# A change to a kernel

A Trainium2 kernel in Tile for eight cores. Each change is traced through the code before it is run; then its result is given, and at the end why.

## The inputs

From the reference program:

~~~python
D_MODEL = 1024
BATCH = 1
SEQ = 2048
DEPTH = 1
CHUNK = 64
SUB_CHUNK = 16
N_SUB = CHUNK // SUB_CHUNK
N_MEM = 256
M_HEADS = 4
M_DK = 128
M_DV = 128
M_QK = M_HEADS * M_DK
M_WIDTH = M_HEADS * M_DV
CONV_W = 4
G_HEADS = 4
G_DK = 64
G_DV = 128
G_QK = G_HEADS * G_DK
G_WIDTH = G_HEADS * G_DV
G_RANK = 16
G_TAU = 16.0
MIX_WIDTH = M_WIDTH + G_WIDTH
X_HEADS = 4
X_DH = D_MODEL // X_HEADS
D_FF = 4 * D_MODEL
ALPHA = (2.0 * DEPTH) ** 0.25
BETA = (8.0 * DEPTH) ** -0.25
LN_EPS = 1e-5
IN_SIZES = (M_QK, M_QK, M_WIDTH, M_WIDTH, M_HEADS, M_HEADS, G_QK, G_QK, G_WIDTH, G_WIDTH, G_RANK)
IN_COLS = sum(IN_SIZES)
IN_SPLITS = tuple(int(s) for s in np.cumsum(IN_SIZES)[:-1])
kernel_name = "hymba_mlstm_gla_deepnorm_memxattn"
_first_inputs = setup_float32
_narrow_inputs = setup_float32
~~~

The reference program's inputs, by name, type and shape, before any split over the cores:

~~~text
x: bfloat16 [1, 2048, 1024]
mem: bfloat16 [1, 256, 1024]
ln_in_g: bfloat16 [1024]
ln_in_b: bfloat16 [1024]
w_in: bfloat16 [1, 1024, 3608]
conv_w: bfloat16 [1, 4, 1024]
conv_b: bfloat16 [1, 1024]
m_i_bias: bfloat16 [1, 4]
m_f_bias: bfloat16 [1, 4]
m_norm_g: bfloat16 [1, 512]
g_lr_w: bfloat16 [1, 16, 256]
g_lr_b: bfloat16 [1, 256]
g_norm_g: bfloat16 [1, 512]
w_out: bfloat16 [1, 1024, 1024]
ln1_g: bfloat16 [1, 1024]
ln1_b: bfloat16 [1, 1024]
x_wq: bfloat16 [1, 1024, 1024]
x_wk: bfloat16 [1, 1024, 1024]
x_wv: bfloat16 [1, 1024, 1024]
x_wo: bfloat16 [1, 1024, 1024]
ln2_g: bfloat16 [1, 1024]
ln2_b: bfloat16 [1, 1024]
w_ff1: bfloat16 [1, 1024, 4096]
w_ff2: bfloat16 [1, 4096, 1024]
ln3_g: bfloat16 [1, 1024]
ln3_b: bfloat16 [1, 1024]
~~~

## The kernel

This version passes the check below. Parts that the changes do not touch are left out, as marked.

~~~python
import math
import ml_dtypes
import numpy as np
import concourse.bass as bass
from concourse import mybir
BF = mybir.dt.bfloat16
F32 = mybir.dt.float32
AF = mybir.ActivationFunctionType
OP = mybir.AluOpType
AX = mybir.AxisListType
ALL8 = ("core_a", "core_b", "hbm")
ALPHA = 2.0 ** 0.25
EPS = 1e-5
LEVELS = (64, 32, 16, 8, 4, 2, 1)
FINE = (16, 8, 4, 2, 1, 0)
C_LV = 0
C_PREF = 7 * 128
C_SUF = 8 * 128
C_ONE = 9 * 128
C_ID = 10 * 128
C_CM = 11 * 128
C_SEL = 12 * 128
C_MSK = 16 * 128
C_END = 16 * 128 + 6 * 32
R_HALO = 0
R_NEG = 1
R_BET = 10
R_END = 10 + 72
def input_shard_spec():
    return {
        "x_wk": (None, None, ALL8),
        "x_wv": (None, None, ALL8),
    }
def const_table():
    u = np.arange(128)[:, None]
    t = np.arange(128)[None, :]
# ... lines 37 to 51 left out
    tt = np.arange(32)[None, :]
# ... lines 53 to 58 left out
    return tab.astype(ml_dtypes.bfloat16)
def rank_table():
    tab = np.zeros((8, R_END), np.float32)
    for r in range(8):
        tab[r, R_HALO] = 1.0 if r > 0 else 0.0
        for q in range(8):
            tab[r, R_NEG + q] = 0.0 if q < r else -1e30
            for j in range(8):
                tab[r, R_BET + q * 8 + j] = 1.0 if q < j < r else 0.0
        for j in range(8):
            tab[r, R_BET + 64 + j] = 1.0 if j < r else 0.0
    return tab
def kernel(tc, ins, outs):
    nc = tc.nc
    out = outs[0]
    V, S, G, T = nc.vector, nc.scalar, nc.gpsimd, nc.tensor
    ctab = nc.inline_tensor(const_table(), name="ctab")
    rtab = nc.inline_tensor(rank_table(), name="rtab")
    eye32 = nc.inline_tensor(np.eye(128, dtype=np.float32), name="eye32")
    PS = bass.MemoryType.PSUM
    pid = nc.sync.partition_id()
    groups = [list(range(8))]
    with tc.tile_pool(name="keep", bufs=1) as kp, tc.tile_pool(
        name="wts", bufs=8
    ) as wp, tc.tile_pool(name="ln", bufs=2) as lp, tc.tile_pool(
        name="ps", bufs=8, space=PS
    ) as pp:
        def bank(dtype=F32):
            return pp.tile([128, 512 if dtype == F32 else 1024], dtype, tag="b", name="bk")
        def wtile(src, shape="p a c"):
            t = wp.tile([128, 8, 512], BF, tag="w", name="w")
            nc.sync.dma_start(out=t[:], in_=src.rearrange("(a p) c -> p a c", p=128))
            return t
        def wtile2(src):
            t = wp.tile([128, 4, 1024], BF, tag="w", name="w2")
            nc.sync.dma_start(out=t[:], in_=src.rearrange("(a p) c -> p a c", p=128))
            return t
        cb = kp.tile([128, C_END], BF, name="cb")
        rt = kp.tile([128, R_END], F32, name="rt")
        idf = kp.tile([128, 128], F32, name="idf")
        vT = kp.tile([128, 88], F32, name="vT")
        eps = kp.tile([128, 2], F32, name="eps")
        hT = kp.tile([128, 8, 260], BF, name="hT")
        h1T = kp.tile([128, 8, 256], BF, name="h1T")
        kvall = kp.tile([128, 8, 512], BF, name="kvall")
        scall = kp.tile([128, 8, 10], F32, name="scall")
        ident = cb[:, C_ID : C_ID + 128]
        V.memset(eps[:, 0:1], EPS)
        V.memset(eps[:, 1:2], EPS / (ALPHA * ALPHA))
        def ln_stats(halves, n, epscol):
            st = lp.tile([128, 2, 6], F32, tag="st", name="st")
            for i, hv in enumerate(halves):
                V.bn_stats(st[:n, i, :], hv)
            mv = lp.tile([128, 2], F32, tag="mv", name="mv")
            V.bn_aggr(mv[:n], st[:n].rearrange("p a b -> p (a b)"))
            rs = lp.tile([128, 2], F32, tag="rs", name="rs")
            S.activation(rs[:n, 0:1], mv[:n, 1:2], AF.Ln, bias=eps[:n, epscol : epscol + 1])
            S.activation(rs[:n, 0:1], rs[:n, 0:1], AF.Exp, scale=-0.5)
            V.scalar_tensor_tensor(rs[:n, 1:2], mv[:n, 0:1], -1.0, rs[:n, 0:1], OP.mult, OP.mult)
            return mv, rs
        def ln_to_T(halves, epscol, dst, off, gcol, tt):
            mv, rs = ln_stats(halves, 128, epscol)
            xh = lp.tile([128, 1024], BF, tag="xh", name="xh")
            V.tensor_scalar(xh[:, 0:512], halves[0], mv[:, 0:1], rs[:, 0:1], OP.subtract, OP.mult)
            S.activation(xh[:, 512:1024], halves[1], AF.Identity, bias=rs[:, 1:2], scale=rs[:, 0:1])
            pt = bank(BF)
            for k in range(8):
                T.transpose(pt[:, k * 128 : (k + 1) * 128], xh[:, k * 128 : (k + 1) * 128], ident)
            for k in range(8):
                d = dst[:, k, off + tt * 128 : off + tt * 128 + 128]
                i = pt[:, k * 128 : (k + 1) * 128]
                if k % 2 == 0:
                    V.tensor_scalar(d, i, vT[:, gcol + k : gcol + k + 1], vT[:, gcol + 8 + k : gcol + 9 + k], OP.mult, OP.add)
                else:
                    S.activation(d, i, AF.Identity, bias=vT[:, gcol + 8 + k : gcol + 9 + k], scale=vT[:, gcol + k : gcol + k + 1])
        with tc.tile_pool(name="mix", bufs=1) as mp:
            def share(tag, shape, name, dt=BF):
                return mp.tile(shape, dt, tag=tag, name=name)
            stall = mp.tile([128, 8, 772], BF, name="stall")
            xm = share("xm", [128, 4, 1024], "xm")
            x = xm[:, 0:2]
            mem = xm[:, 2:4]
            xh3 = share("t1", [128, 1024], "xh3")
            xin = ins["x"][0].rearrange("(a p) d -> p a d", p=128)
            xr = ins["x"][0].rearrange("(c r) d -> c r d", c=8)
            S.dma_start(out=mem, in_=ins["mem"][0].rearrange("(a p) d -> p a d", p=128))
            S.dma_start(out=cb[:], in_=ctab[:, :])
            wk = share("t2", [128, 8, 128], "wk")
            wv = share("t3", [128, 8, 128], "wv")
            S.dma_start(out=wk[:], in_=ins["x_wk"][0].rearrange("(a p) c -> p a c", p=128))
            S.dma_start(out=wv[:], in_=ins["x_wv"][0].rearrange("(a p) c -> p a c", p=128))
            nc.sync.dma_start(out=x, in_=xin[:, bass.ds(pid * 2, 2), :])
            nc.sync.dma_start(out=xh3[0:3, :], in_=xr[bass.ds((pid + 7) % 8, 1), 253:256, :].rearrange("c r d -> (c r) d"))
            nc.sync.dma_start(out=rt[:], in_=rtab[bass.ds(pid, 1), :].rearrange("a b -> (a b)").partition_broadcast(128))
            G.dma_start(out=idf[:], in_=eye32[:, :])
            vrow = mp.tile([128, 128], BF, name="vrow")
            G.dma_start(out=vrow[40:48, :], in_=ins["ln_in_g"].rearrange("(k p) -> k p", p=128))
            G.dma_start(out=vrow[48:56, :], in_=ins["ln_in_b"].rearrange("(k p) -> k p", p=128))
            G.dma_start(out=vrow[0:32, :], in_=ins["conv_w"][0].rearrange("j (k p) -> (j k) p", p=128))
            G.dma_start(out=vrow[32:40, :], in_=ins["conv_b"][0].rearrange("(k p) -> k p", p=128))
            for i, nm in enumerate(("ln1_g", "ln1_b", "ln2_g", "ln2_b")):
                G.dma_start(out=vrow[56 + 8 * i : 64 + 8 * i, :], in_=ins[nm][0].rearrange("(k p) -> k p", p=128))
            wi = ins["w_in"][0]
            wg = mp.tile([128, 8, 24], BF, name="wg")
            nc.sync.dma_start(out=wg[:, :, 0:8], in_=wi[:, 2048:2056].rearrange("(a p) c -> p a c", p=128))
            nc.sync.dma_start(out=wg[:, :, 8:24], in_=wi[:, 3592:3608].rearrange("(a p) c -> p a c", p=128))
            gbias = mp.tile([128, 2], BF, name="gbias")
            G.dma_start(out=gbias[0:4, 0:1], in_=ins["m_i_bias"].rearrange("a b -> b a"))
            G.dma_start(out=gbias[32:36, 1:2], in_=ins["m_f_bias"].rearrange("a b -> b a"))
            glw = mp.tile([128, 256], BF, name="glw")
            G.dma_start(out=glw[0:16, :], in_=ins["g_lr_w"][0])
            G.dma_start(out=glw[16:17, :], in_=ins["g_lr_b"][:, :])
            gbc = mp.tile([128, 1024], BF, name="gbc")
            G.dma_start(out=gbc[:, 0:512], in_=ins["m_norm_g"][0].partition_broadcast(128))
            G.dma_start(out=gbc[:, 512:1024], in_=ins["g_norm_g"][0].partition_broadcast(128))
            w_mk = wtile(wi[:, 512:1024])
            w_mv = wtile(wi[:, 1024:1536])
            w_gqk = wtile(wi[:, 2056:2568])
            w_gv = wtile(wi[:, 2568:3080])
            w_mq = wtile(wi[:, 0:512])
            w_mo = wtile(wi[:, 1536:2048])
            w_gg = wtile(wi[:, 3080:3592])
            w_o = [wtile(ins["w_out"][0][:, i * 512 : (i + 1) * 512]) for i in range(2)]
            w_q = [wtile(ins["x_wq"][0][:, i * 512 : (i + 1) * 512]) for i in range(2)]
            w_xo = [wtile(ins["x_wo"][0][:, i * 512 : (i + 1) * 512]) for i in range(2)]
            w_f1 = [wtile(ins["w_ff1"][0][:, i * 512 : (i + 1) * 512]) for i in range(8)]
            w_f2 = [wtile2(ins["w_ff2"][0][i * 512 : (i + 1) * 512, :]) for i in range(8)]
            AT = mp.tile([128, 2, 2, 2, 128], BF, name="AT")
            G.memset(AT[:], 0.0)
            vp = mp.tile([128, 2, 4, 130], BF, name="vp")
            G.memset(vp[:, :, :, 128:130], 1.0)
            Sg = mp.tile([128, 2, 256], BF, name="Sg")
            G.memset(Sg[:], 0.0)
            glrT = mp.tile([128, 256], BF, name="glrT")
            G.memset(glrT[0:32, :], 1.0)
            MXS = mp.tile([128, 256], BF, name="MXS")
            G.memset(MXS[:], 0.0)
            ones4 = mp.tile([128, 256], F32, name="ones4")
            G.memset(ones4[0:4, :], 1.0)
            sel4 = mp.tile([128, 128], F32, name="sel4")
            G.memset(sel4[0:4, :], 1.0)
            S.preload_act_table_set("natural_log_exp_and_others")
            memT = share("t4", [128, 8, 256], "memT")
            for a in range(2):
                pt = bank(BF)
                for k in range(8):
                    T.transpose(pt[:, k * 128 : (k + 1) * 128], mem[:, a, k * 128 : (k + 1) * 128], ident)
                V.tensor_copy(memT[:, :, a * 128 : (a + 1) * 128], pt[:].rearrange("p (k t) -> p k t", k=8))
            kvm = mp.tile([128, 512], BF, name="kvm")
            pk = bank()
            for k in range(8):
                T.matmul(pk[:, 0:256], wk[:, k, :], memT[:, k, :], start=(k == 0), stop=(k == 7))
            pv = bank()
            for a in range(2):
                for k in range(8):
                    T.matmul(pv[:, a * 128 : (a + 1) * 128], memT[:, k, a * 128 : (a + 1) * 128], wv[:, k, :], start=(k == 0), stop=(k == 7))
            V.tensor_copy(kvm[:, 0:256], pk[:, 0:256])
            V.tensor_copy(kvm[:, 256:512], pv[:, 0:256])
            ptv = bank(BF)
            T.transpose(ptv[:, 0:88], vrow[0:88, :], ident[0:88, 0:88])
            V.tensor_copy(vT[:], ptv[:, 0:88])
            diag = share("t5", [128, 32, 128], "diag")
            for i in range(32):
                V.tensor_scalar(diag[:, i, :], ident, vT[:, i : i + 1], None, OP.mult)
            for tt in range(2):
                ln_to_T([x[:, tt, 0:512], x[:, tt, 512:1024]], 0, hT, 4, 40, tt)
            mv3, rs3 = ln_stats([xh3[0:3, 0:512], xh3[0:3, 512:1024]], 3, 0)
            xn3 = lp.tile([128, 1024], BF, tag="xh", name="xn3")
# ... lines 227 to 230 left out
            h3 = mp.tile([128, 8, 4], F32, name="h3")
            p3v = p3[:, 0:32].rearrange("p (k t) -> p k t", t=4)[:, :, 0:3]
            V.tensor_tensor(h3[:, :, 0:3], p3v, vT[:, 40:48].unsqueeze(2).to_broadcast([128, 8, 3]), OP.mult)
            V.tensor_tensor(h3[:, :, 0:3], h3[:, :, 0:3], vT[:, 48:56].unsqueeze(2).to_broadcast([128, 8, 3]), OP.add)
            V.tensor_scalar(hT[:, :, 1:4], h3[:, :, 0:3], rt[:, R_HALO : R_HALO + 1], None, OP.mult)
            with tc.collective(replica_groups=groups, shared_outs=[kvall[:], scall[:], stall[:]], sems=3) as cc:
                inc = cc.remote_dma_broadcast_einops(kvall[:], kvm[:], remote_sem=cc.sems[0], repeat="R p f -> S p R f")
                cc.wait_inc(cc.sems[0], inc, acquire=[kvall[:]])
                pg = bank()
                for k in range(8):
                    T.matmul(pg[0:4, 0:256], wg[:, k, 0:4], hT[:, k, 4:260], start=(k == 0), stop=(k == 7))
                for k in range(8):
                    T.matmul(pg[32:36, 0:256], wg[:, k, 4:8], hT[:, k, 4:260], start=(k == 0), stop=(k == 7))
                for k in range(8):
                    T.matmul(pg[64:80, 0:256], wg[:, k, 8:24], hT[:, k, 4:260], start=(k == 0), stop=(k == 7))
# ... lines 246 to 258 left out
                la = mp.tile([128, 2, 256], BF, name="la")
# ... lines 260 to 264 left out
                bb = mp.tile([128, 256], F32, name="bb")
                ccm = mp.tile([128, 256], F32, name="ccm")
                mm = mp.tile([128, 256], F32, name="mm")
# ... lines 268 to 270 left out
                dg8 = mp.tile([128, 8], F32, name="dg8")
# ... lines 272 to 277 left out
                sc = mp.tile([128, 10], F32, name="sc")
                V.tensor_copy(sc[:, 0:4], pr[:, 0:4])
                V.tensor_copy(sc[:, 6:10], pr[:, 4:8])
                cT = mp.tile([128, 2, 4], F32, name="cT")
                V.tensor_scalar(cT[:].rearrange("p a b -> p (a b)"), pr[:, 8:16], -0.5 * math.log(128.0), None, OP.add)
                kwt = mp.tile([128, 2, 4], F32, name="kwt")
                V.tensor_tensor(kwt[:], cT[:], sc[:, 6:10].unsqueeze(1).to_broadcast([128, 2, 4]), OP.subtract)
                S.activation(kwt[:], kwt[:], AF.Exp)
                E = mp.tile([128, 2, 2, 10, 128], BF, name="E")
                for ct in range(2):
                    for tt in range(2):
# ... lines 289 to 294 left out
                        T.matmul(e2[:, 128:256], lo, cb[:, C_ONE : C_ONE + 128], start=False, stop=True)
                        T.matmul(e0[:], lh, cb[:, 0:512], start=True, stop=True)
                        T.matmul(e1[:], lh, cb[:, 512:1024], start=True, stop=True)
                        if tt == 1:
                            V.tensor_copy(sc[:, 4 + ct : 5 + ct], e2[:, 255:256])
                        S.activation(E[:, ct, tt, 8:10, :].rearrange("p a b -> p (a b)"), e2[:, 0:256], AF.Exp)
                        S.activation(E[:, ct, tt, 0:4, :].rearrange("p a b -> p (a b)"), e0[:], AF.Exp)
                        S.activation(E[:, ct, tt, 4:8, :].rearrange("p a b -> p (a b)"), e1[:], AF.Exp)
                inc = cc.remote_dma_broadcast_einops(scall[:], sc[:], remote_sem=cc.sems[1], repeat="R p f -> S p R f")
                cc.wait_inc(cc.sems[1], inc, acquire=[scall[:]])
                u = share("t6", [128, 8, 260], "u")
                def projT(w, ci, dst, n0, n1, scale=None, act=False):
                    p = bank()
                    for k in range(8):
                        T.matmul(p[:, 0 : n1 - n0], w[:, k, ci * 128 : (ci + 1) * 128], hT[:, k, n0:n1], start=(k == 0), stop=(k == 7))
                    if act:
                        S.activation(dst, p[:, 0 : n1 - n0], AF.Copy, scale=scale or 1.0)
                    elif scale:
                        V.tensor_scalar(dst, p[:, 0 : n1 - n0], scale, None, OP.mult)
                    else:
                        V.tensor_copy(dst, p[:, 0 : n1 - n0])
                def projN(w, tt):
                    p = bank()
                    for k in range(8):
                        T.matmul(p[:], hT[:, k, 4 + tt * 128 : 132 + tt * 128], w[:, k, :], start=(k == 0), stop=(k == 7))
                    return p
                qk = share("t4", [128, 8, 256], "qk")
                def conv(c, dst):
                    p = bank()
                    for j in range(4):
                        T.matmul(p[:, 0:256], diag[:, j * 8 + c, :], u[:, c, 1 + j : 257 + j], start=(j == 0), stop=(j == 3))
                    S.activation(dst, p[:, 0:256], AF.Silu, bias=vT[:, 32 + c : 33 + c])
                for c in range(4):
                    projT(w_mk, c, u[:, 4 + c, 1:260], 1, 260)
                for tt in range(2):
                    p = projN(w_mv, tt)
                    V.tensor_copy(vp[:, tt, :, 0:128], p[:].rearrange("p (h e) -> p h e", h=4))
                for c in range(4):
                    conv(4 + c, qk[:, 4 + c, :])
                qg = mp.tile([128, 2, 256], BF, name="qg")
                kg = mp.tile([128, 2, 256], BF, name="kg")
                for c in range(2):
                    projT(w_gqk, 2 + c, kg[:, c, :], 4, 260)
                gv = mp.tile([128, 2, 512], BF, name="gv")
# ... lines 339 to 341 left out
                st = mp.tile([128, 772], BF, name="stm")
# ... lines 343 to 356 left out
                KS = mp.tile([128, 2, 2, 128], BF, name="KS")
# ... lines 358 to 361 left out
                KSt = mp.tile([128, 2, 2, 128], BF, name="KSt")
# ... lines 363 to 368 left out
                p = bank()
                for ct in range(2):
                    for par in range(2):
                        h = 2 * ct + par
                        for tt in range(2):
                            T.matmul(p[par * 64 : par * 64 + 64, ct * 128 : (ct + 1) * 128], KSt[:, ct, tt, par * 64 : par * 64 + 64], gv[:, tt, h * 128 : (h + 1) * 128], start=(tt == 0), stop=(tt == 1))
                V.tensor_copy(st[:, 516:772], p[:, 0:256])
                inc = cc.remote_dma_broadcast_einops(stall[:], st[:], remote_sem=cc.sems[2], repeat="R p f -> S p R f")
                cc.wait_inc(cc.sems[2], inc, acquire=[stall[:]])
            T1 = mp.tile([128, 9, 6, 8], F32, name="T1")
            scv = scall[:, :, 0:6].rearrange("p j h -> p h j")
            betw = rt[:, R_BET : R_BET + 72].rearrange("p (r j) -> p r j", j=8)
            for r in range(9):
                V.tensor_tensor(T1[:, r], scv, betw[:, r, :].unsqueeze(1).to_broadcast([128, 6, 8]), OP.mult)
            A9 = mp.tile([128, 9, 6], F32, name="A9")
            V.tensor_reduce(A9[:].rearrange("p r h -> p (r h)"), T1[:].rearrange("p r h j -> p (r h) j"), AX.X, OP.add)
            V.tensor_tensor(A9[:, 0:8, 0:4], A9[:, 0:8, 0:4], scall[:, :, 0:4], OP.add)
            V.tensor_tensor(A9[:, 0:8, 0:4], A9[:, 0:8, 0:4], scall[:, :, 6:10], OP.add)
            V.tensor_tensor(A9[:], A9[:], rt[:, R_NEG : R_NEG + 9].unsqueeze(2).to_broadcast([128, 9, 6]), OP.add)
            m0 = mp.tile([128, 6], F32, name="m0")
            V.memset(m0[:], 0.0)
            V.tensor_reduce(m0[:, 0:4], A9[:, :, 0:4].rearrange("p r h -> p h r"), AX.X, OP.max)
            w9 = mp.tile([128, 9, 6], F32, name="w9")
            V.tensor_tensor(w9[:], A9[:], m0[:].unsqueeze(1).to_broadcast([128, 9, 6]), OP.subtract)
            S.activation(w9[:], w9[:], AF.Exp)
            Dw = mp.tile([128, 7, 6, 128], BF, name="Dw")
            for r in range(7):
                for h in range(6):
                    V.tensor_scalar(Dw[:, r, h, :], ident, w9[:, r, h : h + 1], None, OP.mult)
            m0d = mp.tile([128, 4], F32, name="m0d")
            m0c = mp.tile([128, 1], F32, name="m0c")
            V.tensor_tensor(m0d[0:4, :], m0[0:4, 0:4], idf[0:4, 0:4], OP.mult)
            V.reduce_sum(m0c[0:4, :], m0d[0:4, :], AX.X)
            mx = share("sff", [128, 256], "mx", F32)
            V.tensor_scalar(mx[0:4, :], mm[0:4, :], m0c[0:4, 0:1], None, OP.max)
            hi = mp.tile([128, 256], BF, name="hi")
# ... lines 405 to 415 left out
            flo = mp.tile([128, 2, 4], F32, name="flo")
            S.activation(flo[:].rearrange("p a b -> p (a b)"), pn[:, 0:8], AF.Exp)
            W = mp.tile([128, 4, 384], BF, name="W")
            bet = share("t2", [128, 4, 256], "bet")
            for h in range(4):
# ... lines 421 to 423 left out
                T.matmul(p[:, 256:512], sl, MXS[0:96, :], start=True, stop=False, skip_group_check=True)
                T.matmul(p[:, 256:384], ident, cb[:, C_CM : C_CM + 128], start=False, stop=False, skip_group_check=True)
                T.matmul(p[:, 384:512], ident, cb[:, C_CM : C_CM + 128], start=False, stop=True, skip_group_check=True)
                S.activation(bet[:, h, :], p[:, 0:256], AF.Exp, bias=m0[:, h : h + 1], scale=-1.0)
                S.activation(W[:, h, 0:256], p[:, 128:384], AF.Exp, bias=cT[:, 0, h : h + 1], scale=-1.0)
                S.activation(W[:, h, 256:384], p[:, 384:512], AF.Exp, bias=cT[:, 1, h : h + 1], scale=-1.0)
            for c in range(4):
                projT(w_mq, c, u[:, c, 1:260], 1, 260)
            for c in range(2):
                projT(w_gqk, c, qg[:, c, :], 4, 260, scale=0.125)
            for c in range(4):
                conv(c, qk[:, c, :])
            gate = mp.tile([128, 2, 1024], BF, name="gate")
            for tt in range(2):
                p = projN(w_mo, tt)
                S.activation(gate[:, tt, 0:512], p[:], AF.Tanh, scale=0.5)
                p = projN(w_gg, tt)
                S.activation(gate[:, tt, 512:1024], p[:], AF.Silu)
            gm = share("t1", [128, 1024], "gm")
            V.tensor_scalar(gm[:, 0:512], gbc[:, 0:512], 0.5 / ALPHA, None, OP.mult)
            V.tensor_scalar(gm[:, 512:1024], gbc[:, 512:1024], 1.0 / ALPHA, None, OP.mult)
            for tt in range(2):
                V.tensor_scalar(gate[:, tt, 0:512], gate[:, tt, 0:512], 1.0, None, OP.add)
                V.tensor_tensor(gate[:, tt, :], gate[:, tt, :], gm[:], OP.mult)
            qb = share("t3", [128, 4, 256], "qb")
            V.tensor_tensor(qb[:], qk[:, 0:4, :], bet[:], OP.mult)
            SW = mp.tile([128, 4, 384], BF, name="SW")
            for h in range(4):
                p = bank()
                kT = qk[:, 4 + h, :]
                T.matmul(p[:, 0:128], kT[:, 0:128], qk[:, h, 128:256], start=True, stop=True)
                T.matmul(p[:, 128:256], kT[:, 0:128], qk[:, h, 0:128], start=True, stop=True)
                T.matmul(p[:, 256:384], kT[:, 128:256], qk[:, h, 128:256], start=True, stop=True)
                V.tensor_tensor(SW[:, h, :], p[:, 0:384], W[:, h, :], OP.mult)
            QLf = share("t5", [128, 32, 128], "QL")
            QL = QLf[:, 0:28].rearrange("p (i l) s -> p i l s", i=4)
            KLf = share("xm", [128, 4, 1024], "KL")
            KL = KLf[:].rearrange("p a b -> p (a b)")[:, 0:3584].rearrange("p (i l s) -> p i l s", i=4, l=7)
            Ev = E[:].rearrange("p c t l s -> p (c t) l s")
            kgf = kg[:].rearrange("p c (t s) -> p (c t) s", t=2)
            qgf = qg[:].rearrange("p c (t s) -> p (c t) s", t=2)
            V.tensor_tensor(KL, Ev[:, :, 0:7, :], kgf.unsqueeze(2).to_broadcast([128, 4, 7, 128]), OP.mult)
            V.tensor_tensor(QL, Ev[:, :, 0:7, :], qgf.unsqueeze(2).to_broadcast([128, 4, 7, 128]), OP.mult)
            QI = mp.tile([128, 2, 2, 128], BF, name="QI")
            QO = mp.tile([128, 2, 128], BF, name="QO")
            KO = mp.tile([128, 2, 128], BF, name="KO")
# ... lines 470 to 473 left out
            AO = mp.tile([128, 2, 2, 128], BF, name="AO")
            Ad = mp.tile([128, 2, 4, 32], BF, name="Ad")
            for par in range(2):
# ... lines 477 to 500 left out
                tmp = mp.tile([128, 6, 4, 32], F32, name="tmp")
# ... lines 502 to 509 left out
            Cb = mp.tile([128, 4, 130], BF, name="Cb")
# ... lines 511 to 526 left out
            for tt in range(2):
                y = lp.tile([128, 1024], BF, tag="y", name="y")
# ... lines 529 to 550 left out
                sm = lp.tile([128, 10, 8], F32, tag="sm", name="sm")
                bs = lp.tile([128, 8, 6], F32, tag="bs", name="bs")
                mvs = lp.tile([128, 8, 2], F32, tag="mvs", name="mvs")
# ... lines 554 to 564 left out
                V.memset(sm[:, 1, 4:8], 1.0)
                V.reciprocal(sm[:, 1, 0:4], sm[:, 0, 0:4])
                V.tensor_tensor(sm[:, 2, 0:4], mvs[:, 0:4, 1], sm[:, 1, 0:4], OP.mult)
                V.tensor_tensor(sm[:, 2, 0:4], sm[:, 2, 0:4], sm[:, 1, 0:4], OP.mult)
                V.tensor_tensor(sm[:, 2, 4:8], mvs[:, 4:8, 0], mvs[:, 4:8, 0], OP.mult)
                V.tensor_tensor(sm[:, 2, 4:8], sm[:, 2, 4:8], mvs[:, 4:8, 1], OP.add)
                S.activation(sm[:, 3, :], sm[:, 2, :], AF.Ln, bias=eps[:, 0:1])
                S.activation(sm[:, 3, :], sm[:, 3, :], AF.Exp, scale=-0.5)
                V.tensor_tensor(sm[:, 4, :], sm[:, 3, :], sm[:, 1, :], OP.mult)
                V.scalar_tensor_tensor(sm[:, 5, 0:4], mvs[:, 0:4, 0], -1.0, sm[:, 4, 0:4], OP.mult, OP.mult)
                for h in range(4):
                    S.activation(y[:, h * 128 : (h + 1) * 128], ph[h // 2][:, (h % 2) * 129 : (h % 2) * 129 + 128], AF.Identity, bias=sm[:, 5, h : h + 1], scale=sm[:, 4, h : h + 1])
                V.tensor_tensor(y[:, 0:512], y[:, 0:512], gate[:, tt, 0:512], OP.mult)
                for h in range(4):
                    V.scalar_tensor_tensor(y[:, 512 + h * 128 : 640 + h * 128], pgo[:, h * 128 : (h + 1) * 128], sm[:, 4, 4 + h : 5 + h], gate[:, tt, 512 + h * 128 : 640 + h * 128], OP.mult, OP.mult)
# ... lines 580 to 584 left out
                S.copy(yT[:, 4:8, tt * 128 : (tt + 1) * 128], ptv2[:, 4:8])
            def proj_res(lhs, ws, res, roff, tt):
                zs = []
                for i in range(2):
                    p = bank()
                    for k in range(8):
                        T.matmul(p[:], lhs[:, k, tt * 128 : (tt + 1) * 128], ws[i][:, k, :], start=(k == 0), stop=False, skip_group_check=True)
                    for k in range(4):
                        T.matmul(p[:, k * 128 : (k + 1) * 128], res[:, 4 * i + k, roff + tt * 128 : roff + tt * 128 + 128], ident, start=False, stop=(k == 3), skip_group_check=True)
                    zs.append(p[:])
                return zs
# ... lines 596 to 598 left out
        with tc.tile_pool(name="att", bufs=1, reuse_waits="tile") as ap:
            h2T = ap.tile([128, 8, 256], BF, name="h2T")
            qx = ap.tile([128, 8, 256], BF, name="qx")
            oT = ap.tile([128, 8, 256], BF, name="oT")
            hid = ap.tile([128, 32, 256], BF, name="hid")
            og = [ap.tile([128, 8, 1024], BF, name=f"og{i}") for i in range(2)]
            g3 = ap.tile([128, 2048], BF, name="g3")
# ... lines 606 to 608 left out
            for tt in range(2):
# ... lines 610 to 618 left out
                Pm = ap.tile([128, 4, 256], BF, name="Pm", tag="Pm", bufs=2)
                sx = ap.tile([128, 3, 4], F32, name="sx", tag="sx", bufs=2)
# ... lines 621 to 635 left out
            for tt in range(2):
                ts_ = slice(tt * 128, tt * 128 + 128)
                PT = ap.tile([128, 8, 128], BF, name="PT", tag="PT", bufs=2)
# ... lines 639 to 659 left out
            def ffn1(c, n0, n1):
                p = bank()
                for k in range(8):
                    T.matmul(p[:, 0 : n1 - n0], w_f1[c // 4][:, k, (c % 4) * 128 : (c % 4 + 1) * 128], h2T[:, k, n0:n1], start=(k == 0), stop=(k == 7))
                r = ap.tile([128, 256], BF, name="r", tag="r", bufs=3)
                S.activation(r[:, 0 : n1 - n0], p[:, 0 : n1 - n0], AF.Relu, scale=rsc)
                V.tensor_tensor(hid[:, c, n0:n1], r[:, 0 : n1 - n0], r[:, 0 : n1 - n0], OP.mult)
# ... lines 667 to 672 left out
            with tc.collective(replica_groups=groups, shared_outs=[og[0][:], og[1][:]], sems=2) as cc:
                for tt in range(2):
# ... lines 675 to 683 left out
                    of = ap.tile([128, 1024], BF, name="of", tag="of", bufs=2)
# ... lines 685 to 689 left out
                    inc = cc.remote_dma_broadcast_einops(og[tt][:], of[:], remote_sem=cc.sems[tt], repeat="R p f -> S p R f")
                    cc.wait_inc(cc.sems[tt], inc, acquire=[og[tt][:]])
            ov = out[0].rearrange("(r a p) d -> a p r d", r=8, a=2)
            for tt in range(2):
                nc.sync.dma_start(out=ov[tt], in_=og[tt][:])
~~~

## The check

Each version is built for the chip and then run in the instruction-level simulator with its race detector on. The run must end, and the outputs must be finite and agree with the reference within bounds. A version can fail by a data race, a semaphore race, a deadlock, NaN or inf, wrong values, a read of memory that it has not written, or a refusal by the build. The simulator fills memory that was never written with NaN and refuses most reads of bytes that still belong to an earlier tile. Tile gives a tile its slot at its first write; tiles of one tag take their slots in the order in which the code first writes them, while other ready work may be reordered; a deadlock over slots is found when the kernel is built.

## Change 1, to the kernel above

~~~diff
--- before.py
+++ after.py
@@ -85,26 +85,34 @@
     ) as pp:
         def bank(dtype=F32):
             return pp.tile([128, 512 if dtype == F32 else 1024], dtype, tag="b", name="bk")
-        def wtile(src, shape="p a c"):
-            t = wp.tile([128, 8, 512], BF, tag="w", name="w")
-            nc.sync.dma_start(out=t[:], in_=src.rearrange("(a p) c -> p a c", p=128))
+        def raw(i):
+            return getattr(i, "ins", i)
+        def dep(later, earlier, sync=True):
+            cls = mybir.DependencyClass.Sync if sync else mybir.DependencyClass.NoSync
+            tc.add_manual_dep(raw(later), raw(earlier).name, mybir.DependencyInfo(cls, mybir.DependencyReason.DATA), reason="pacing")
+        wq_hist = []
+        def paced(i):
+            if len(wq_hist) >= 2:
+                dep(i, wq_hist[-2])
+            wq_hist.append(i)
+            return i
+        def wtile(src, cols=512):
+            t = wp.tile([128, 4096 // cols, cols], BF, tag="w", name="w")
+            paced(nc.sync.dma_start(out=t[:], in_=src.rearrange("(a p) c -> p a c", p=128)))
             return t
         def wtile2(src):
-            t = wp.tile([128, 4, 1024], BF, tag="w", name="w2")
-            nc.sync.dma_start(out=t[:], in_=src.rearrange("(a p) c -> p a c", p=128))
-            return t
+            return wtile(src, 1024)
         cb = kp.tile([128, C_END], BF, name="cb")
         rt = kp.tile([128, R_END], F32, name="rt")
         idf = kp.tile([128, 128], F32, name="idf")
         vT = kp.tile([128, 88], F32, name="vT")
-        eps = kp.tile([128, 2], F32, name="eps")
+        eps = kp.tile([128, 8], F32, name="eps")
         hT = kp.tile([128, 8, 260], BF, name="hT")
         h1T = kp.tile([128, 8, 256], BF, name="h1T")
         kvall = kp.tile([128, 8, 512], BF, name="kvall")
         scall = kp.tile([128, 8, 10], F32, name="scall")
         ident = cb[:, C_ID : C_ID + 128]
-        V.memset(eps[:, 0:1], EPS)
-        V.memset(eps[:, 1:2], EPS / (ALPHA * ALPHA))
+        G.memset(eps[:], -0.5)
         def ln_stats(halves, n, epscol):
             st = lp.tile([128, 2, 6], F32, tag="st", name="st")
             for i, hv in enumerate(halves):
@@ -112,8 +120,8 @@
             mv = lp.tile([128, 2], F32, tag="mv", name="mv")
             V.bn_aggr(mv[:n], st[:n].rearrange("p a b -> p (a b)"))
             rs = lp.tile([128, 2], F32, tag="rs", name="rs")
-            S.activation(rs[:n, 0:1], mv[:n, 1:2], AF.Ln, bias=eps[:n, epscol : epscol + 1])
-            S.activation(rs[:n, 0:1], rs[:n, 0:1], AF.Exp, scale=-0.5)
+            V.tensor_scalar(rs[:n, 1:2], mv[:n, 1:2], EPS if epscol == 0 else EPS / (ALPHA * ALPHA), None, OP.add)
+            G.tensor_tensor(rs[:n, 0:1], rs[:n, 1:2], eps[:n, 0:1], OP.pow)
             V.scalar_tensor_tensor(rs[:n, 1:2], mv[:n, 0:1], -1.0, rs[:n, 0:1], OP.mult, OP.mult)
             return mv, rs
         def ln_to_T(halves, epscol, dst, off, gcol, tt):
@@ -141,44 +149,48 @@
             xh3 = share("t1", [128, 1024], "xh3")
             xin = ins["x"][0].rearrange("(a p) d -> p a d", p=128)
             xr = ins["x"][0].rearrange("(c r) d -> c r d", c=8)
-            S.dma_start(out=mem, in_=ins["mem"][0].rearrange("(a p) d -> p a d", p=128))
-            S.dma_start(out=cb[:], in_=ctab[:, :])
-            wk = share("t2", [128, 8, 128], "wk")
-            wv = share("t3", [128, 8, 128], "wv")
-            S.dma_start(out=wk[:], in_=ins["x_wk"][0].rearrange("(a p) c -> p a c", p=128))
-            S.dma_start(out=wv[:], in_=ins["x_wv"][0].rearrange("(a p) c -> p a c", p=128))
-            nc.sync.dma_start(out=x, in_=xin[:, bass.ds(pid * 2, 2), :])
+            nc.sync.dma_start(out=ident, in_=ctab[:, C_ID : C_ID + 128])
+            vrow = mp.tile([128, 128], BF, name="vrow")
+            S.dma_start(out=vrow[40:48, :], in_=ins["ln_in_g"].rearrange("(k p) -> k p", p=128))
+            S.dma_start(out=vrow[48:56, :], in_=ins["ln_in_b"].rearrange("(k p) -> k p", p=128))
+            S.dma_start(out=vrow[0:32, :], in_=ins["conv_w"][0].rearrange("j (k p) -> (j k) p", p=128))
+            S.dma_start(out=vrow[32:40, :], in_=ins["conv_b"][0].rearrange("(k p) -> k p", p=128))
+            nc.sync.dma_start(out=x[:, 0:1], in_=xin[:, bass.ds(pid * 2, 1), :])
+            nc.sync.dma_start(out=x[:, 1:2], in_=xin[:, bass.ds(pid * 2 + 1, 1), :])
             nc.sync.dma_start(out=xh3[0:3, :], in_=xr[bass.ds((pid + 7) % 8, 1), 253:256, :].rearrange("c r d -> (c r) d"))
-            nc.sync.dma_start(out=rt[:], in_=rtab[bass.ds(pid, 1), :].rearrange("a b -> (a b)").partition_broadcast(128))
-            G.dma_start(out=idf[:], in_=eye32[:, :])
-            vrow = mp.tile([128, 128], BF, name="vrow")
-            G.dma_start(out=vrow[40:48, :], in_=ins["ln_in_g"].rearrange("(k p) -> k p", p=128))
-            G.dma_start(out=vrow[48:56, :], in_=ins["ln_in_b"].rearrange("(k p) -> k p", p=128))
-            G.dma_start(out=vrow[0:32, :], in_=ins["conv_w"][0].rearrange("j (k p) -> (j k) p", p=128))
-            G.dma_start(out=vrow[32:40, :], in_=ins["conv_b"][0].rearrange("(k p) -> k p", p=128))
+            wi = ins["w_in"][0]
+            wg = mp.tile([128, 8, 24], BF, name="wg")
+            S.dma_start(out=wg[:, :, 0:8], in_=wi[:, 2048:2056].rearrange("(a p) c -> p a c", p=128))
+            S.dma_start(out=wg[:, :, 8:24], in_=wi[:, 3592:3608].rearrange("(a p) c -> p a c", p=128))
+            glw = mp.tile([128, 256], BF, name="glw")
+            S.dma_start(out=glw[0:16, :], in_=ins["g_lr_w"][0])
+            S.dma_start(out=glw[16:17, :], in_=ins["g_lr_b"][:, :])
             for i, nm in enumerate(("ln1_g", "ln1_b", "ln2_g", "ln2_b")):
                 G.dma_start(out=vrow[56 + 8 * i : 64 + 8 * i, :], in_=ins[nm][0].rearrange("(k p) -> k p", p=128))
-            wi = ins["w_in"][0]
-            wg = mp.tile([128, 8, 24], BF, name="wg")
-            nc.sync.dma_start(out=wg[:, :, 0:8], in_=wi[:, 2048:2056].rearrange("(a p) c -> p a c", p=128))
-            nc.sync.dma_start(out=wg[:, :, 8:24], in_=wi[:, 3592:3608].rearrange("(a p) c -> p a c", p=128))
             gbias = mp.tile([128, 2], BF, name="gbias")
             G.dma_start(out=gbias[0:4, 0:1], in_=ins["m_i_bias"].rearrange("a b -> b a"))
             G.dma_start(out=gbias[32:36, 1:2], in_=ins["m_f_bias"].rearrange("a b -> b a"))
-            glw = mp.tile([128, 256], BF, name="glw")
-            G.dma_start(out=glw[0:16, :], in_=ins["g_lr_w"][0])
-            G.dma_start(out=glw[16:17, :], in_=ins["g_lr_b"][:, :])
-            gbc = mp.tile([128, 1024], BF, name="gbc")
-            G.dma_start(out=gbc[:, 0:512], in_=ins["m_norm_g"][0].partition_broadcast(128))
-            G.dma_start(out=gbc[:, 512:1024], in_=ins["g_norm_g"][0].partition_broadcast(128))
             w_mk = wtile(wi[:, 512:1024])
+            nc.sync.dma_start(out=cb[:, 0:C_ID], in_=ctab[:, 0:C_ID])
+            nc.sync.dma_start(out=rt[:], in_=rtab[bass.ds(pid, 1), :].rearrange("a b -> (a b)").partition_broadcast(128))
+            nc.sync.dma_start(out=idf[:], in_=eye32[:, :])
             w_mv = wtile(wi[:, 1024:1536])
             w_gqk = wtile(wi[:, 2056:2568])
             w_gv = wtile(wi[:, 2568:3080])
             w_mq = wtile(wi[:, 0:512])
+            nc.sync.dma_start(out=cb[:, C_ID + 128 :], in_=ctab[:, C_ID + 128 :])
             w_mo = wtile(wi[:, 1536:2048])
+            gbc = mp.tile([128, 1024], BF, name="gbc")
+            nc.sync.dma_start(out=gbc[:, 0:512], in_=ins["m_norm_g"][0].partition_broadcast(128))
+            nc.sync.dma_start(out=gbc[:, 512:1024], in_=ins["g_norm_g"][0].partition_broadcast(128))
             w_gg = wtile(wi[:, 3080:3592])
+            paced(nc.sync.dma_start(out=mem, in_=ins["mem"][0].rearrange("(a p) d -> p a d", p=128)))
+            wk = share("t2", [128, 8, 128], "wk")
+            wv = share("t3", [128, 8, 128], "wv")
+            paced(nc.sync.dma_start(out=wk[:], in_=ins["x_wk"][0].rearrange("(a p) c -> p a c", p=128)))
+            paced(nc.sync.dma_start(out=wv[:], in_=ins["x_wv"][0].rearrange("(a p) c -> p a c", p=128)))
             w_o = [wtile(ins["w_out"][0][:, i * 512 : (i + 1) * 512]) for i in range(2)]
+            w_o_dma = wq_hist[-2]
             w_q = [wtile(ins["x_wq"][0][:, i * 512 : (i + 1) * 512]) for i in range(2)]
             w_xo = [wtile(ins["x_wo"][0][:, i * 512 : (i + 1) * 512]) for i in range(2)]
             w_f1 = [wtile(ins["w_ff1"][0][:, i * 512 : (i + 1) * 512]) for i in range(8)]
@@ -198,28 +210,14 @@
             sel4 = mp.tile([128, 128], F32, name="sel4")
             G.memset(sel4[0:4, :], 1.0)
             S.preload_act_table_set("natural_log_exp_and_others")
-            memT = share("t4", [128, 8, 256], "memT")
-            for a in range(2):
-                pt = bank(BF)
-                for k in range(8):
-                    T.transpose(pt[:, k * 128 : (k + 1) * 128], mem[:, a, k * 128 : (k + 1) * 128], ident)
-                V.tensor_copy(memT[:, :, a * 128 : (a + 1) * 128], pt[:].rearrange("p (k t) -> p k t", k=8))
-            kvm = mp.tile([128, 512], BF, name="kvm")
-            pk = bank()
-            for k in range(8):
-                T.matmul(pk[:, 0:256], wk[:, k, :], memT[:, k, :], start=(k == 0), stop=(k == 7))
-            pv = bank()
-            for a in range(2):
-                for k in range(8):
-                    T.matmul(pv[:, a * 128 : (a + 1) * 128], memT[:, k, a * 128 : (a + 1) * 128], wv[:, k, :], start=(k == 0), stop=(k == 7))
-            V.tensor_copy(kvm[:, 0:256], pk[:, 0:256])
-            V.tensor_copy(kvm[:, 256:512], pv[:, 0:256])
             ptv = bank(BF)
             T.transpose(ptv[:, 0:88], vrow[0:88, :], ident[0:88, 0:88])
             V.tensor_copy(vT[:], ptv[:, 0:88])
             diag = share("t5", [128, 32, 128], "diag")
-            for i in range(32):
-                V.tensor_scalar(diag[:, i, :], ident, vT[:, i : i + 1], None, OP.mult)
+            dv4 = diag[:].rearrange("p (j c) q -> p j c q", j=4)
+            vw4 = vT[:, 0:32].rearrange("p (j c) -> p j c", j=4)
+            for c in (4, 5, 6, 7, 0, 1, 2, 3):
+                G.tensor_tensor(dv4[:, :, c, :], ident.unsqueeze(1).to_broadcast([128, 4, 128]), vw4[:, :, c : c + 1].to_broadcast([128, 4, 128]), OP.mult)
             for tt in range(2):
                 ln_to_T([x[:, tt, 0:512], x[:, tt, 512:1024]], 0, hT, 4, 40, tt)
             mv3, rs3 = ln_stats([xh3[0:3, 0:512], xh3[0:3, 512:1024]], 3, 0)
@@ -234,8 +232,6 @@
             V.tensor_tensor(h3[:, :, 0:3], h3[:, :, 0:3], vT[:, 48:56].unsqueeze(2).to_broadcast([128, 8, 3]), OP.add)
             V.tensor_scalar(hT[:, :, 1:4], h3[:, :, 0:3], rt[:, R_HALO : R_HALO + 1], None, OP.mult)
             with tc.collective(replica_groups=groups, shared_outs=[kvall[:], scall[:], stall[:]], sems=3) as cc:
-                inc = cc.remote_dma_broadcast_einops(kvall[:], kvm[:], remote_sem=cc.sems[0], repeat="R p f -> S p R f")
-                cc.wait_inc(cc.sems[0], inc, acquire=[kvall[:]])
                 pg = bank()
                 for k in range(8):
                     T.matmul(pg[0:4, 0:256], wg[:, k, 0:4], hT[:, k, 4:260], start=(k == 0), stop=(k == 7))
@@ -299,7 +295,7 @@
                             V.tensor_copy(sc[:, 4 + ct : 5 + ct], e2[:, 255:256])
                         S.activation(E[:, ct, tt, 8:10, :].rearrange("p a b -> p (a b)"), e2[:, 0:256], AF.Exp)
                         S.activation(E[:, ct, tt, 0:4, :].rearrange("p a b -> p (a b)"), e0[:], AF.Exp)
-                        S.activation(E[:, ct, tt, 4:8, :].rearrange("p a b -> p (a b)"), e1[:], AF.Exp)
+                        elast = S.activation(E[:, ct, tt, 4:8, :].rearrange("p a b -> p (a b)"), e1[:], AF.Exp)
                 inc = cc.remote_dma_broadcast_einops(scall[:], sc[:], remote_sem=cc.sems[1], repeat="R p f -> S p R f")
                 cc.wait_inc(cc.sems[1], inc, acquire=[scall[:]])
                 u = share("t6", [128, 8, 260], "u")
@@ -323,7 +319,9 @@
                     p = bank()
                     for j in range(4):
                         T.matmul(p[:, 0:256], diag[:, j * 8 + c, :], u[:, c, 1 + j : 257 + j], start=(j == 0), stop=(j == 3))
-                    S.activation(dst, p[:, 0:256], AF.Silu, bias=vT[:, 32 + c : 33 + c])
+                    i = S.activation(dst, p[:, 0:256], AF.Silu, bias=vT[:, 32 + c : 33 + c])
+                    dep(i, elast, sync=False)
+                    return i
                 for c in range(4):
                     projT(w_mk, c, u[:, 4 + c, 1:260], 1, 260)
                 for tt in range(2):
@@ -372,9 +370,45 @@
                         h = 2 * ct + par
                         for tt in range(2):
                             T.matmul(p[par * 64 : par * 64 + 64, ct * 128 : (ct + 1) * 128], KSt[:, ct, tt, par * 64 : par * 64 + 64], gv[:, tt, h * 128 : (h + 1) * 128], start=(tt == 0), stop=(tt == 1))
-                V.tensor_copy(st[:, 516:772], p[:, 0:256])
+                dep(w_o_dma, V.tensor_copy(st[:, 516:772], p[:, 0:256]))
                 inc = cc.remote_dma_broadcast_einops(stall[:], st[:], remote_sem=cc.sems[2], repeat="R p f -> S p R f")
                 cc.wait_inc(cc.sems[2], inc, acquire=[stall[:]])
+                for c in range(4):
+                    projT(w_mq, c, u[:, c, 1:260], 1, 260)
+                for c in range(2):
+                    projT(w_gqk, c, qg[:, c, :], 4, 260, scale=0.125)
+                for c in range(4):
+                    conv(c, qk[:, c, :])
+                gate = mp.tile([128, 2, 1024], BF, name="gate")
+                for tt in range(2):
+                    p = projN(w_mo, tt)
+                    S.activation(gate[:, tt, 0:512], p[:], AF.Tanh, scale=0.5)
+                    p = projN(w_gg, tt)
+                    silu_last = S.activation(gate[:, tt, 512:1024], p[:], AF.Silu)
+                gm = share("t1", [128, 1024], "gm")
+                V.tensor_scalar(gm[:, 0:512], gbc[:, 0:512], 0.5 / ALPHA, None, OP.mult)
+                V.tensor_scalar(gm[:, 512:1024], gbc[:, 512:1024], 1.0 / ALPHA, None, OP.mult)
+                for tt in range(2):
+                    V.tensor_scalar(gate[:, tt, 0:512], gate[:, tt, 0:512], 1.0, None, OP.add)
+                    V.tensor_tensor(gate[:, tt, :], gate[:, tt, :], gm[:], OP.mult)
+                memT = share("t4", [128, 8, 256], "memT")
+                for a in range(2):
+                    pt = bank(BF)
+                    for k in range(8):
+                        T.transpose(pt[:, k * 128 : (k + 1) * 128], mem[:, a, k * 128 : (k + 1) * 128], ident)
+                    V.tensor_copy(memT[:, :, a * 128 : (a + 1) * 128], pt[:].rearrange("p (k t) -> p k t", k=8))
+                kvm = mp.tile([128, 512], BF, name="kvm")
+                pk = bank()
+                for k in range(8):
+                    T.matmul(pk[:, 0:256], wk[:, k, :], memT[:, k, :], start=(k == 0), stop=(k == 7))
+                pv = bank()
+                for a in range(2):
+                    for k in range(8):
+                        T.matmul(pv[:, a * 128 : (a + 1) * 128], memT[:, k, a * 128 : (a + 1) * 128], wv[:, k, :], start=(k == 0), stop=(k == 7))
+                V.tensor_copy(kvm[:, 0:256], pk[:, 0:256])
+                V.tensor_copy(kvm[:, 256:512], pv[:, 0:256])
+                inc = cc.remote_dma_broadcast_einops(kvall[:], kvm[:], remote_sem=cc.sems[0], repeat="R p f -> S p R f")
+                cc.wait_inc(cc.sems[0], inc, acquire=[kvall[:]])
             T1 = mp.tile([128, 9, 6, 8], F32, name="T1")
             scv = scall[:, :, 0:6].rearrange("p j h -> p h j")
             betw = rt[:, R_BET : R_BET + 72].rearrange("p (r j) -> p r j", j=8)
@@ -390,11 +424,10 @@
             V.tensor_reduce(m0[:, 0:4], A9[:, :, 0:4].rearrange("p r h -> p h r"), AX.X, OP.max)
             w9 = mp.tile([128, 9, 6], F32, name="w9")
             V.tensor_tensor(w9[:], A9[:], m0[:].unsqueeze(1).to_broadcast([128, 9, 6]), OP.subtract)
-            S.activation(w9[:], w9[:], AF.Exp)
+            dep(S.activation(w9[:], w9[:], AF.Exp), silu_last, sync=False)
             Dw = mp.tile([128, 7, 6, 128], BF, name="Dw")
             for r in range(7):
-                for h in range(6):
-                    V.tensor_scalar(Dw[:, r, h, :], ident, w9[:, r, h : h + 1], None, OP.mult)
+                G.tensor_tensor(Dw[:, r], ident.unsqueeze(1).to_broadcast([128, 6, 128]), w9[:, r, :].unsqueeze(2).to_broadcast([128, 6, 128]), OP.mult)
             m0d = mp.tile([128, 4], F32, name="m0d")
             m0c = mp.tile([128, 1], F32, name="m0c")
             V.tensor_tensor(m0d[0:4, :], m0[0:4, 0:4], idf[0:4, 0:4], OP.mult)
@@ -427,24 +460,6 @@
                 S.activation(bet[:, h, :], p[:, 0:256], AF.Exp, bias=m0[:, h : h + 1], scale=-1.0)
                 S.activation(W[:, h, 0:256], p[:, 128:384], AF.Exp, bias=cT[:, 0, h : h + 1], scale=-1.0)
                 S.activation(W[:, h, 256:384], p[:, 384:512], AF.Exp, bias=cT[:, 1, h : h + 1], scale=-1.0)
-            for c in range(4):
-                projT(w_mq, c, u[:, c, 1:260], 1, 260)
-            for c in range(2):
-                projT(w_gqk, c, qg[:, c, :], 4, 260, scale=0.125)
-            for c in range(4):
-                conv(c, qk[:, c, :])
-            gate = mp.tile([128, 2, 1024], BF, name="gate")
-            for tt in range(2):
-                p = projN(w_mo, tt)
-                S.activation(gate[:, tt, 0:512], p[:], AF.Tanh, scale=0.5)
-                p = projN(w_gg, tt)
-                S.activation(gate[:, tt, 512:1024], p[:], AF.Silu)
-            gm = share("t1", [128, 1024], "gm")
-            V.tensor_scalar(gm[:, 0:512], gbc[:, 0:512], 0.5 / ALPHA, None, OP.mult)
-            V.tensor_scalar(gm[:, 512:1024], gbc[:, 512:1024], 1.0 / ALPHA, None, OP.mult)
-            for tt in range(2):
-                V.tensor_scalar(gate[:, tt, 0:512], gate[:, tt, 0:512], 1.0, None, OP.add)
-                V.tensor_tensor(gate[:, tt, :], gate[:, tt, :], gm[:], OP.mult)
             qb = share("t3", [128, 4, 256], "qb")
             V.tensor_tensor(qb[:], qk[:, 0:4, :], bet[:], OP.mult)
             SW = mp.tile([128, 4, 384], BF, name="SW")
@@ -462,7 +477,7 @@
             Ev = E[:].rearrange("p c t l s -> p (c t) l s")
             kgf = kg[:].rearrange("p c (t s) -> p (c t) s", t=2)
             qgf = qg[:].rearrange("p c (t s) -> p (c t) s", t=2)
-            V.tensor_tensor(KL, Ev[:, :, 0:7, :], kgf.unsqueeze(2).to_broadcast([128, 4, 7, 128]), OP.mult)
+            G.tensor_tensor(KL, Ev[:, :, 0:7, :], kgf.unsqueeze(2).to_broadcast([128, 4, 7, 128]), OP.mult)
             V.tensor_tensor(QL, Ev[:, :, 0:7, :], qgf.unsqueeze(2).to_broadcast([128, 4, 7, 128]), OP.mult)
             QI = mp.tile([128, 2, 2, 128], BF, name="QI")
             QO = mp.tile([128, 2, 128], BF, name="QO")
@@ -568,8 +583,8 @@
                 V.tensor_tensor(sm[:, 2, 0:4], sm[:, 2, 0:4], sm[:, 1, 0:4], OP.mult)
                 V.tensor_tensor(sm[:, 2, 4:8], mvs[:, 4:8, 0], mvs[:, 4:8, 0], OP.mult)
                 V.tensor_tensor(sm[:, 2, 4:8], sm[:, 2, 4:8], mvs[:, 4:8, 1], OP.add)
-                S.activation(sm[:, 3, :], sm[:, 2, :], AF.Ln, bias=eps[:, 0:1])
-                S.activation(sm[:, 3, :], sm[:, 3, :], AF.Exp, scale=-0.5)
+                V.tensor_scalar(sm[:, 2, :], sm[:, 2, :], EPS, None, OP.add)
+                G.tensor_tensor(sm[:, 3, :], sm[:, 2, :], eps[:], OP.pow)
                 V.tensor_tensor(sm[:, 4, :], sm[:, 3, :], sm[:, 1, :], OP.mult)
                 V.scalar_tensor_tensor(sm[:, 5, 0:4], mvs[:, 0:4, 0], -1.0, sm[:, 4, 0:4], OP.mult, OP.mult)
                 for h in range(4):
~~~

### Trace

1. The hunks, in diff order.
 - Helpers: `raw`, `dep`, `paced` (each weight load depends on the one two before it); `wtile` takes `cols`; `wtile2` calls it with 1024, so the shape is [128, 4, 1024] as before. Tag `w`, 8 slots.
 - `eps` grows to [128, 8], filled by `G.memset(eps[:], -0.5)`.
 - `ln_stats`: Ln/Exp becomes an add on `V` and `OP.pow` on `G`, on `rs`.
 - Loads: reordered and moved between queues; `cb` arrives in three pieces, `x` in two; `mem`, `wk` (tag t2), `wv` (tag t3) come late; `w_o_dma` is recorded.
 - The `memT`/`kvm` block (tag t4, tags t2/t3 read) leaves the front; `diag` (t5) moves to `G`, 8 instructions.
 - Broadcast on `cc.sems[0]` leaves the start of the collective.
 - `elast`, and `conv` with a NoSync edge.
 - End of the collective: `dep(w_o_dma, ...)`, then the q projections, `gate`, `gm` (t1), then `memT` (t4), `kvm`, and the broadcast on `cc.sems[0]`.
 - `w9` Exp gets an edge to `silu_last`; `Dw` moves to `G`.
 - Old q/gate block removed; `KL` multiply moves to `G`; per-token normalisation uses `OP.pow`.

2. Pacing. `paced` runs at load 0 with an empty history and at load 1 with length 1, so neither gets an edge. Load 2 depends on load 0. The last of the 16 feed-forward loads depends on the load two before it. Every edge points to an earlier load, so the chain has no loop in itself. `w_o_dma = wq_hist[-2]` follows two `w_o` loads, so it is the first `w_o` load.

3. Does `dep(w_o_dma, V.tensor_copy(st[:, 516:772], ...))` close a loop? It makes a load written earlier wait for a copy written later. The copy needs `KSt` and `gv`, hence `w_gqk`, `w_gv`, `hT` and `E`. Those weights are loads 2 and 3, while the first `w_o` load is after `mem`, `wk` and `wv`. Slots: `w_mk, w_mv, w_gqk, w_gv, w_mq, w_mo, w_gg` take 7 of 8, and the first `w_o` takes the eighth without any release. Nothing printed that the copy needs comes from `w_o`. No loop is visible here. Whether the builder accepts an edge to a later instruction is something the Trainium skill does not say.

4. `ln_stats` values. `rs[:n,1:2]` gets variance + EPS, `rs[:n,0:1]` gets that to the power `eps[:n,0:1]` = -0.5, and then `rs[:n,1:2]` is overwritten with -mean times `rs[:n,0:1]`. The overwrite comes after the pow reads it, and Tile tracks that WAR. All of it lies in SBUF, so `G` may touch it; the Trainium skill's GPSIMD page forbids that engine only PSUM. For n = 3, `eps[:3, 0:1]` was written by the full memset.

5. Normalisation at the end: `sm[:, 2, :]` is [128, 8], as is `eps[:]`. Columns 0:4 and 4:8 of `sm[:,2]` are both written before the added `V.tensor_scalar`. Each needed byte has its writer. Other readers of `eps` in the left-out lines cannot be checked.

6. Constants and transposes. `ident` is written by the first sync load; `cb[:, 0:C_ID]` and `cb[:, C_ID + 128 :]` cover the rest, so all of `C_END` has a writer. `vrow` rows 0:32, 32:40, 40:48, 48:56 and 56:88 are all loaded before `vrow[0:88, :]` is read in program order.

7. `diag` on `G`: `dv4[:, :, c, :]` is [128, 4, 128] at index j*8+c, `vw4[:, :, c:c+1]` picks `vT` column j*8+c. For c = 4, j = 3 this is 28 on both sides; for c = 3, j = 0 it is 3. The eight passes cover all 32. `Dw[:, r]` is [128, 6, 128] with `w9[:, r, :]` broadcast: same values as the removed loop. `KL` reads `E` and `kg`, both SBUF.

8. The moved `memT`. `mp` has `bufs=1`, so tag `t4` has a single slot. In the code before the change, the first writer of `t4` was `memT`, then `qk`. Now the order is `qk = share("t4", ...)`, first written by `conv(4 + c, qk[:, 4 + c, :])`, then `memT`, first written by `V.tensor_copy(memT[:, :, a * 128 : (a + 1) * 128], ...)` after `gate`. Does `qk` finish before `memT` wants the slot? No: two printed reads of `qk` come after `memT`: `V.tensor_tensor(qb[:], qk[:, 0:4, :], bet[:], OP.mult)` and the `SW` matmuls with `kT = qk[:, 4 + h, :]`. Release of a tile depends on all its accessors, so the `a = 0` copy into `memT` waits for those reads.

9. Can those reads run without `memT`? The `qb` multiply writes `qb = share("t3", ...)`, and `t3` has one slot, held by `wv = share("t3", ...)`, first written by its paced load. `wv` is read by `T.matmul(pv[...], memT[:, k, ...], wv[:, k, :], ...)`, 16 matmuls that all read `memT`. So:
 - `memT` copy waits for `qk`'s release, which needs the `qb` multiply;
 - the `qb` multiply waits for `wv`'s release, which needs the `pv` matmuls;
 - the `pv` matmuls wait for the `memT` copy.
 That is a closed cycle.

10. A second cycle through `t2`. `bet = share("t2", ...)` is first written by `S.activation(bet[:, h, :], ...)` at h = 0. The slot is held by `wk`, whose reader is `T.matmul(pk[:, 0:256], wk[:, k, :], memT[:, k, :], ...)`. `bet` is an input of the `qb` multiply, which must precede `qk`'s release. So `memT` waits on `qk`, `qk` on `qb`, `qb` on `bet`, `bet` on `wk`, `wk` on `memT`.

11. Could a reorder avoid it? Putting `memT` into `t4` ahead of `qk` would break both cycles, but tiles of one tag are first written in code order, and `qk` is written first. Likewise `wv` before `qb` and `wk` before `bet`. Ready work may move, yet the `memT` copy, `qb` multiply and `bet` activation are never ready. None of the links hangs on a left-out line.

12. Remaining places. `gm` on `t1` follows `xh3`, last read by the LN of three rows, which has no need of `gm`; that one is plain. `KL` on `xm` needs the `mem` transposes into PSUM, which precede `memT`'s copy and do not need `KL`. The broadcast on `cc.sems[0]` keeps one increment and one wait, only later, and `kvall` is first needed in the attention stage; it sits behind the stuck `kvm`. The `w9` edge to `silu_last` points backwards and adds no loop.

13. Weighing. The pow path, the constants and the `G` broadcasts trace to the right bytes and values. The late `memT` takes the single `t4` slot after `qk` while `qk` still has readers that themselves wait on `wv` and `wk`, whose readers need `memT`. This holds on every schedule and is met while slots are assigned, before any value exists. The forecast is a slot deadlock reported by the build.

Verdict before the run: it deadlocks (chance of passing: 3 in 100).

### Result

The version deadlocked.

~~~text
concourse.bass_interp.DeadlockException: Deadlock detected!
Tile memT_757 (needed by I-767, InstTensorCopy from kernel.py::399) is waiting for a slot of tag 't4' of pool 'mix' (bufs=1); all of that tag's slots are held by qk_443.
Tile w_188 (needed by I-189, InstDMACopy from kernel.py::101) is waiting for a slot of tag 'w' (without tag= or offset=, a tile's tag is its name) of pool 'wts' (bufs=8); all of that tag's slots are held by w_172, w_174, w_176, w_178, w_180, w_182, w_184, w_186.
If the tiles on a line above must be live at the same time, raise bufs= for their tag or give some of them another tag.
Core 0, ins I-191, InstDMACopy from kernel.py::101 deadlocked waiting for instruction I-189, InstDMACopy from kernel.py::101 to start in instruction I-191
Core 0, ins I-193, InstDMACopy from kernel.py::101 deadlocked waiting for instruction I-189, InstDMACopy from kernel.py::101 to complete in instruction I-193
Core 0, ins I-201, InstDMACopy from kernel.py::101 deadlocked waiting for instruction I-197, InstDMACopy from concourse/kernel
~~~

## Trying a fix

Steps 8 and 9 found this: I-767, the copy into memT_757, wants the one t4 slot held by qk_443, as the moved memT line asks. Spacing suggests w_188 is w_f1[2], queued behind w_o_dma's tile. Tag t5 suits: diag is finished, QL comes later. The message is cut after I-201.

~~~diff
--- before.py
+++ after.py
@@ -392,5 +392,5 @@
                     V.tensor_scalar(gate[:, tt, 0:512], gate[:, tt, 0:512], 1.0, None, OP.add)
                     V.tensor_tensor(gate[:, tt, :], gate[:, tt, :], gm[:], OP.mult)
-                memT = share("t4", [128, 8, 256], "memT")
+                memT = share("t5", [128, 8, 256], "memT")
                 for a in range(2):
                     pt = bank(BF)
~~~

The last diag readers, conv(c, ...), precede memT and need nothing from it. Then pk and pv can run, freeing wk, wv and memT for bet, qb and QL. Tag t5 already holds 32 * 128 elements against 8 * 256, so space does not grow. Remaining risks are left-out users of t5 or eps, and faults after the deadlock, such as OP.pow or a race, that no run has yet reached. Chance of passing: 82 in 100.

The patched version passed the check.

The run confirms that `memT` in `t5` opens the circle and that no later fault trips the check; the patched version was not run on a chip. The patch cures the fault and keeps the whole change. It gives up some freedom: the first copy into `memT` waits for the `conv` matmuls on `diag`, and `QL` waits for `pk` and `pv`. Tag `t6`, held by `u`, is another candidate, if no left-out line stands in the way.

## Why change 1 failed

The rule that decides the case is stated under the check: a tile takes its slot at its first write, in code order within a tag. With one slot, the later tile also waits for every reader of the earlier one. Before the change `memT` came first in `t4`, and `pk` and `pv` read it before `qk` was first written.

On a chip. The build stops while the instructions are being ordered, so no program exists and nothing reaches a chip.

The trace in hindsight. Steps 8 to 10 decided it: `memT` behind `qk` in the one slot of `t4`, then `qb` behind `wv` and `bet` behind `wk`. The message names the first link; the rest is read from the code. The doubt in step 3, whether the builder accepts an edge to a later instruction, is settled: the patched version keeps `dep(w_o_dma, ...)` and passes. The holders of tag `w` in the message are not the eight tiles which step 3 lists. The names up to `w_188` are numbered two apart, one tile and one load each, and nine such loads in a row are written only from `w_o` onward, so the seven early weights had already been released. The trace did not foresee that second line. In step 12, the claims on the last read of `xh3` and the first need of `kvall` rest partly on left-out lines.

To carry over. When a block is moved later and its tile shares a one-slot tag, list the tag's tiles in the new first-write order and check that every reader of the earlier tile can finish without the moved tile, following the slots those readers' own outputs and inputs need.
